# A change to a kernel

A Trainium2 kernel in Tile. Each change is traced through the code before it is run; then its result is given, and at the end why.

## The inputs

From the reference program:

~~~python
D_MODEL = 1024
BATCH = 1
SEQ = 512
DEPTH = 1
CHUNK = 64
N_META = 16
Q_BLOCK = 128
A_HEADS = 8
A_KV_HEADS = 2
A_HEAD_DIM = 64
IDX_HEADS = 8
IDX_DIM = 32
TOPK_MAX = 256
A_Q = A_HEADS * A_HEAD_DIM
A_KV = A_KV_HEADS * A_HEAD_DIM
IDX_Q = IDX_HEADS * IDX_DIM
A_COLS = A_Q + 2 * A_KV + IDX_Q + IDX_DIM + IDX_HEADS
R_HEADS = 8
R_HEAD_DIM = 64
R_WIDTH = R_HEADS * R_HEAD_DIM
W_LORA = 64
A_LORA = 64
G_LORA = 128
R_COLS = 3 * R_WIDTH + W_LORA + A_LORA + G_LORA
GN_EPS = 64e-5
GATE_COLS = 2 * D_MODEL
IN_COLS = A_COLS + R_COLS + GATE_COLS
N_EXPERTS = 16
N_GROUPS = 4
EXPERTS_PER_GROUP = N_EXPERTS // N_GROUPS
TOP_K_EXPERTS = 2
D_EXPERT = 512
LN_EPS = 1e-5
ALPHA = (2 * DEPTH) ** 0.25
BETA = (8 * DEPTH) ** -0.25
kernel_name = 'hybrid_dsa_rwkv7_grouped_moe_deepnorm'
~~~

## The kernel

This version passes the check below. Parts that the changes do not touch are left out, as marked.

~~~python
import math
from contextlib import ExitStack
import concourse.bass as bass
import concourse.tile as tile
from concourse import mybir
from concourse._compat import with_exitstack
F32 = mybir.dt.float32
F32R = mybir.dt.float32r
I32 = mybir.dt.int32
AF = mybir.ActivationFunctionType
ALU = mybir.AluOpType
AX = mybir.AxisListType
PSUM = bass.MemoryType.PSUM
DRAM = bass.MemoryType.DRAM
D = 1024
KT = 8
T = 512
NM = 16
NTOK = T + NM
HA = NM + 256
NCH = 9
LN_EPS = 1e-5
GN_EPS = 64e-5
ALPHA = 2.0 ** 0.25
# ... lines 25 to 30 stand in the diff
TOPK = 128
INADM, PICKED, NOTSEL = -1e38, -3e38, -1e30
SD = math.exp(-0.5)
CG, CMU, CW0, CA0, CKK, CKA, CRK, CGG, CGB = 0, 16, 30, 34, 38, 42, 46, 50, 54
NCOL = 58
@with_exitstack
def trunk(ctx, tc, I, out, probe=None):
    nc = tc.nc
    V, A, G, PE, SP = nc.vector, nc.scalar, nc.gpsimd, nc.tensor, nc.sync
    probe = probe or (lambda *a: None)
    const = ctx.enter_context(tc.tile_pool(name="const", bufs=1))
    ps = ctx.enter_context(tc.tile_pool(name="ps", bufs=1, space=PSUM))
    dram = ctx.enter_context(tc.tile_pool(name="dram", bufs=1, space=DRAM))
    def bank(name, tag="ps"):
        return ps.tile([128, 512], F32, name=name, tag=tag, bufs=BANKS[tag])
    jp = const.tile([128, 128], I32, name="jp")
    G.iota(jp, pattern=[[1, 128]], base=0, channel_multiplier=-1)
    ident = const.tile([128, 128], F32, name="ident")
    V.tensor_scalar(ident, jp, 0.0, None, op0=ALU.is_equal)
    tp = const.tile([128, 2, 64], I32, name="tp")
    G.iota(tp, pattern=[[0, 2], [1, 64]], base=0, channel_multiplier=-1)
    gmask = const.tile([128, 2, 64], F32, name="gmask")
    for h in range(2):
        hs = slice(h * 64, h * 64 + 64)
        V.tensor_scalar(gmask[hs, 0, :], tp[hs, 0, :], float(-64 * h), None, op0=ALU.is_ge)
        V.tensor_scalar(gmask[hs, 1, :], tp[hs, 1, :], float(-64 * h), None, op0=ALU.is_gt)
    bones = const.tile([128, 128], F32, name="bones")
    V.memset(bones, 0.0)
    V.memset(bones[0:64, 0:64], 1.0)
    V.memset(bones[64:128, 64:128], 1.0)
    rmask = const.tile([128, NCH, 64], F32, name="rmask")
    V.memset(rmask, 1.0)
    V.memset(rmask[:, :, 0:1], 0.0)
    wr = const.tile([128, KT, NE], F32, name="wr")
# ... lines 65 to 68 left out
    V.tensor_scalar(lower, jp, 0.0, None, op0=ALU.is_gt)
    dec16 = const.tile([128, NE], F32, name="dec16")
    G.iota(dec16, pattern=[[-1, NE]], base=NE, channel_multiplier=0, allow_small_or_imprecise_dtypes=True)
    tok1 = const.tile([128, 4], F32, name="tok1")
    G.iota(tok1, pattern=[[128, 4]], base=1, channel_multiplier=1, allow_small_or_imprecise_dtypes=True)
    slotr = const.tile([128, 128], F32, name="slotr")
    G.iota(slotr, pattern=[[1, 128]], base=0, channel_multiplier=0, allow_small_or_imprecise_dtypes=True)
    sdat = const.tile([128, 4, NE, 2], F32, name="sdat")
    dummy = const.tile([128, 1], F32, name="dummy")
    G.iota(dummy, pattern=[[0, 1]], base=T + 1, channel_multiplier=1, allow_small_or_imprecise_dtypes=True)
# ... lines 79 to 83 left out
    wst = ctx.enter_context(tc.tile_pool(name="wst", bufs=2))
# ... lines 85 to 91 left out
    cols = const.tile([128, NCOL], F32, name="cols")
# ... lines 93 to 99 left out
    def rstd_of(dst, var, eps, n):
        V.tensor_scalar(dst, var, eps, None, op0=ALU.add)
        G.tensor_tensor(dst, dst, nhalf[:n, 0:dst.shape[-1]], op=ALU.pow)
    def normalize(pool, x, n, eng):
        st = pool.tile([128, 2, 6], F32, name="bst", bufs=2)
        for j in range(2):
            V.bn_stats(st[:n, j, :], x[:n, j * 512:(j + 1) * 512])
        mv = pool.tile([128, 4], F32, name="bmv", bufs=2)
        V.bn_aggr(mv[:n, 0:2], st[:n])
        rstd_of(mv[:n, 2:3], mv[:n, 1:2], LN_EPS, n)
        if eng is A:
            V.scalar_tensor_tensor(mv[:n, 3:4], mv[:n, 0:1], -1.0, mv[:n, 2:3], op0=ALU.mult, op1=ALU.mult)
            A.activation(x[:n], x[:n], AF.Identity, scale=mv[:n, 2:3], bias=mv[:n, 3:4])
        else:
            V.tensor_scalar(x[:n], x[:n], mv[:n, 0:1], mv[:n, 2:3], op0=ALU.subtract, op1=ALU.mult)
    xts = {}
    for i in (0, 4, 1, 2, 3):
        xts[i] = xin.tile([128, D], F32, name="xt", bufs=5)
        SP.dma_start(xts[i][:NM if i == 4 else 128], I["meta"] if i == 4 else I["x"][i * 128:(i + 1) * 128, :])
# ... lines 119 to 121 left out
    A.dma_start(cols, I["cols"])
    for i in (0, 4, 1, 2, 3):
        n = NM if i == 4 else 128
# ... lines 125 to 127 left out
        (V if i == 4 else G).tensor_add(xt[:n], xt[:n], lnb[:n])
        if i == 4:
            p = bank("tr")
            pv = p.rearrange("p (k t) -> p k t", k=32)[:, 0:KT, :]
            for k in range(KT):
                PE.transpose(pv[:, k, :], xt[:n, k * 128:(k + 1) * 128], ident[:n, :n])
            A.activation(hthi[:, :, 0:NM], pv, AF.Copy)
            V.tensor_tensor(htlo[:, :, 0:NM], pv, hthi[:, :, 0:NM], op=ALU.subtract)
        else:
            SP.dma_start(h_dram[i * 128:(i + 1) * 128, :], xt)
            for half in range(2):
                p = bank("tr")
                pv = p.rearrange("p (k t) -> p k t", k=4)
                for k in range(4):
                    kk = half * 4 + k
                    PE.transpose(pv[:, k, :], xt[:, kk * 128:(kk + 1) * 128], ident)
                sl = (slice(None), slice(half * 4, half * 4 + 4), slice(NM + i * 128, NM + (i + 1) * 128))
                A.activation(hthi[sl], pv, AF.Copy)
                V.tensor_tensor(htlo[sl], pv, hthi[sl], op=ALU.subtract)
    acc_dram = dram.tile([T + 128, D], F32, name="acc_dram")
    zt = xin.tile([128, D], F32, name="zt", tag="xt", bufs=5)
    G.memset(zt, 0.0)
# ... lines 150 to 171 stand in the diff
        pa, pb = bank("pa", "acc"), bank("pb", "acc")
        proj(pa[:, 0:HA], hi, lo, 0, HA)
        proj(pb[:, 0:256], hi, lo, HA, NTOK)
        return pa[:, 0:HA], pb[:, 0:256]
    def proj_real(t):
        hi, lo = wtile(t)
        pa = bank("pa", "acc")
        proj(pa, hi, lo, NM, NTOK)
        return pa
    rkstack = hts.enter_context(ExitStack())
    rk = rkstack.enter_context(tc.tile_pool(name="rk", bufs=1))
    rt = rkstack.enter_context(tc.tile_pool(name="rt", bufs=1))
    omm = const.tile([128, 14], F32, name="omm")
    V.tensor_scalar(omm, cols[:, CMU:CMU + 14], -1.0, 1.0, op0=ALU.mult, op1=ALU.add)
    hcol = const.tile([128, 24], F32, name="hcol")
    V.tensor_scalar(hcol[:, 0:8], cols[:, CW0:CW0 + 8], 0.5, None, op0=ALU.mult)
    V.tensor_scalar(hcol[:, 8:12], cols[:, CKA:CKA + 4], 0.5, None, op0=ALU.mult)
    V.tensor_scalar(hcol[:, 12:16], cols[:, CKA:CKA + 4], -0.5, 1.0, op0=ALU.mult, op1=ALU.add)
    V.tensor_scalar(hcol[:, 16:20], cols[:, CKK:CKK + 4], -1.0, None, op0=ALU.mult)
    V.tensor_scalar(hcol[:, 20:24], cols[:, CKK:CKK + 4], 0.5, None, op0=ALU.mult)
    hsel = const.tile([128, 32], F32, name="hsel")
    V.memset(hsel, 0.0)
    V.memset(hsel[0:64, 0:1], 1.0)
    V.memset(hsel[64:128, 1:2], 1.0)
    waup = const.tile([128, 512], F32, name="waup")
# ... lines 197 to 296 stand in the diff
        V.scalar_tensor_tensor(bk[:, :, 0:64], sq, hcol[:, 20 + p:21 + p], e2, op0=ALU.mult, op1=ALU.mult)
# ... lines 298 to 337 stand in the diff
        for b in range(2):
            bs = slice(b * 32, b * 32 + 32)
            SP.dma_start(rho[b * Q:b * Q + Q], H.ssc.rearrange("h c t -> (h c) t")[:, bs])
            SP.dma_start(lp[b * Q:b * Q + Q], lsc[:, bs, bs])
        V.reciprocal(rho[:NQ], rho[:NQ])
        mt = rk.tile([128, 32, 32], F32, name="mt")
        G.memset(mt, 0.0)
        G.memset(mt.rearrange("p a b -> p (a b)")[:, 0:1024:33], 1.0)
        tmp = rk.tile([128, 256], F32, name="tmp")
        V.tensor_tensor(lp[:NQ], lp[:NQ], rho[:NQ].unsqueeze(2).to_broadcast([NQ, 32, 32]), op=ALU.mult)
        for s in range(31):
            n_, m_ = 31 - s, s + 1
            tv = tmp[:NQ, 0:n_ * m_].rearrange("p (a b) -> p a b", a=n_)
            V.tensor_tensor(tv, lp[:NQ, s, s + 1:32].unsqueeze(2).to_broadcast([NQ, n_, m_]),
                            mt[:NQ, s, 0:m_].unsqueeze(1).to_broadcast([NQ, n_, m_]), op=ALU.mult)
# ... lines 353 to 360 stand in the diff
        SP.dma_start(pm1[0:32], msc.rearrange("q j s -> j q s"))
        for b in range(2):
            SP.dma_start(gq[b * 32:b * 32 + 32, :, 64 + b * 32:96 + b * 32],
                         fsc[b * Q:b * Q + Q].rearrange("q s t -> s q t"))
        for q0 in range(0, Q, 16):
            m = min(16, Q - q0)
            b = bank("pmg").rearrange("p (q s) -> p q s", q=16)
            for q in range(m):
                PE.matmul(b[32:64, q, :], gq[0:32, q0 + q, 96:128], pm1[0:32, q0 + q, :], start=True, stop=True)
            A.activation(pm1[32:64, q0:q0 + m], b[32:64, 0:m], AF.Copy)
        for q0 in range(0, Q, 16):
            m = min(16, Q - q0)
            b = bank("pmh").rearrange("p (q s) -> p q s", q=16)
# ... lines 374 to 430 stand in the diff
                PE.matmul(yb[h % 2][ts, h // 2, :], rav[hs, h // 2, c, 0:64], ds[hs, h // 2, :],
# ... lines 432 to 476 stand in the diff
        proj(b[0:40, 0:t1 - t0], wihi, wilo, t0, t1, 40)
        A.activation(kw[0:40, t0:t1], b[0:40, 0:t1 - t0], AF.Copy)
    kir = sel.tile([128, NTOK], F32, name="kir")
    for r in range(4):
        A.dma_start(kir[32 * r:32 * r + 32], kw[0:32])
    wtm = sel.tile([128, 4, 8], F32, name="wtm")
    b = bank("pwi")
    for i in range(4):
        PE.transpose(b[:, 8 * i:8 * i + 8], kw[32:40, NM + i * 128:NM + i * 128 + 128], ident[32:40, 32:40])
    V.tensor_copy(wtm, b.rearrange("p (i h) -> p i h", h=8)[:, 0:4, :])
    qit = sel.tile([128, 2, T], F32, name="qit")
# ... lines 488 to 494 stand in the diff
        A.activation(qt[:, t, :], pa, AF.Copy)
    kt_ = qk.tile([128, NTOK], F32, name="kt_")
    vt = qk.tile([128, NTOK], F32, name="vt", tag="gst", bufs=2)
    for t, dst in ((20, kt_), (21, vt)):
        pa, pb = proj_all(t)
        A.activation(dst[:, 0:HA], pa, AF.Copy)
        A.activation(dst[:, HA:NTOK], pb, AF.Copy)
    vtm = qk.tile([128, 5, 128], F32, name="vtm")
    b = bank("pv")
    for j in range(4):
        PE.transpose(b[:, j * 128:(j + 1) * 128], vt[:, j * 128:(j + 1) * 128], ident)
    V.tensor_copy(vtm[:, 0:4, :], b.rearrange("p (j f) -> p j f", j=4))
# ... lines 507 to 512 stand in the diff
    biases = []
    def select(i):
        n = NM + 128 * (i + 1)
        acc = sel.tile([128, n], F32, name="acc%d" % i)
        for h in range(8):
            g, r = divmod(h, 4)
            for t0, t1 in segs(i):
                b = bank("psc", "at")
                PE.matmul(b[:, 0:t1 - t0], qit[32 * r:32 * r + 32, g, i * 128:i * 128 + 128],
                          kir[32 * r:32 * r + 32, t0:t1], start=True, stop=True)
                rl = sel.tile([128, NTOK], F32, name="rl", bufs=2)
                A.activation(rl[:, 0:t1 - t0], b[:, 0:t1 - t0], AF.Relu)
                if h == 0:
                    V.tensor_scalar(acc[:, t0:t1], rl[:, 0:t1 - t0], wtm[:, i, 0:1], None, op0=ALU.mult)
                else:
                    V.scalar_tensor_tensor(acc[:, t0:t1], rl[:, 0:t1 - t0], wtm[:, i, h:h + 1], acc[:, t0:t1],
                                           op0=ALU.mult, op1=ALU.add)
        G.memset(acc[0:64, n - 64:n], INADM)
        m8 = sel.tile([128, 8], F32, name="m8", bufs=2)
        for _ in range(TOPK // 8):
            V.max(m8, acc[:, 0:n])
            V.match_replace(acc[:, 0:n], m8, acc[:, 0:n], PICKED)
        V.tensor_scalar(acc, acc, PICKED, NOTSEL, op0=ALU.is_gt, op1=ALU.mult)
        G.memset(acc[0:64, n - 64:n], NOTSEL)
        biases.append(acc)
# ... lines 538 to 556 stand in the diff
    atstack = hts.enter_context(ExitStack())
    at = atstack.enter_context(tc.tile_pool(name="at", bufs=1, reuse_waits="tile"))
    oahi = mgp.tile([128, 4, T], F32R, name="oahi")
    oalo = mgp.tile([128, 4, T], F32R, name="oalo")
    def attend(i):
        n = NM + 128 * (i + 1)
        S = at.tile([128, 8, NTOK], F32, name="S", bufs=2)
        mx = at.tile([128, 16], F32, name="mx", bufs=2)
        sm = at.tile([128, 16], F32, name="sm", bufs=2)
        for t in range(4):
            for g in range(2):
                h = t + 4 * g
                for si, (t0, t1) in enumerate(segs(i)):
                    b = bank("psq", "at")
                    PE.matmul(b[:, 0:t1 - t0], qt[g * 64:g * 64 + 64, t, i * 128:(i + 1) * 128],
                              kt_[g * 64:g * 64 + 64, t0:t1], start=True, stop=True)
                    V.tensor_tensor_reduce(S[:, h, t0:t1], b[:, 0:t1 - t0], biases[i][:, t0:t1], 0.125,
                                           mx[:, h:h + 1] if si else -3e38, ALU.add, ALU.max, mx[:, h:h + 1])
                V.tensor_scalar(mx[:, 8 + h:9 + h], mx[:, h:h + 1], -1.0, None, op0=ALU.mult)
                A.activation(S[:, h, 0:n], S[:, h, 0:n], AF.Exp, bias=mx[:, 8 + h:9 + h], accum_out=sm[:, h:h + 1])
                V.reciprocal(sm[:, 8 + h:9 + h], sm[:, h:h + 1])
                V.tensor_scalar(S[:, h, 0:n], S[:, h, 0:n], sm[:, 8 + h:9 + h], None, op0=ALU.mult)
        o = bank("po")
        for j in range(i + 2):
            kk = 128 if j <= i else NM
            pT = at.tile([128, 8, 128], F32, name="pT", bufs=3)
            for g in range(2):
                b = bank("ppt")
                for t in range(4):
                    PE.transpose(b[0:kk, t * 128:(t + 1) * 128], S[:, 4 * g + t, j * 128:j * 128 + kk], ident)
                bv = b[0:kk].rearrange("p (h q) -> p h q", h=4)
                if g:
                    V.tensor_copy(pT[0:kk, 4:8], bv)
                else:
                    A.activation(pT[0:kk, 0:4], bv, AF.Copy)
            for g in range(2):
                PE.matmul(o[g * 64:g * 64 + 64, :], vtm[0:kk, j, g * 64:g * 64 + 64],
                          pT[0:kk, 4 * g:4 * g + 4, :], start=(j == 0), stop=(j == i + 1))
        ov = o.rearrange("p (h q) -> p h q", h=4)
        A.activation(oahi[:, :, i * 128:(i + 1) * 128], ov, AF.Copy)
        V.tensor_tensor(oalo[:, :, i * 128:(i + 1) * 128], ov, oahi[:, :, i * 128:(i + 1) * 128], op=ALU.subtract)
# ... lines 598 to 601 left out
    V.tensor_scalar(hbg, cols[:, CG:CG + 16], 0.5, None, op0=ALU.mult)
    for t in range(16):
        pa = proj_real(22 + t)
        gs_ = qk.tile([128, T], F32, name="gs_", tag="gst", bufs=2)
        c = 8 * (t % 2) + t // 2
        A.activation(gs_, pa, AF.Tanh, scale=0.5, bias=hbg[:, c:c + 1])
        SP.dma_start(g_dram[t], gs_)
# ... lines 609 to 611 left out
    A.activation(obhi, obt, AF.Copy)
    G.tensor_tensor(oblo, obt, obhi, op=ALU.subtract)
# ... lines 614 to 619 left out
    def fetch(k):
        for _ in range(k):
# ... lines 622 to 625 left out
            SP.dma_start(r, I["we"][e, c])
# ... lines 627 to 630 left out
    mthi = mtp.tile([128, KT, T], F32R, name="mthi")
    mtlo = mtp.tile([128, KT, T], F32R, name="mtlo")
    mg2s = ctx.enter_context(ExitStack())
    mg2 = mg2s.enter_context(tc.tile_pool(name="mg2", bufs=1, reuse_waits="tile"))
    for d in range(KT):
        gts = []
        for g in range(2):
            gt_ = mg2.tile([128, T], F32, name="gt%d" % g, bufs=2)
            SP.dma_start(gt_, g_dram[2 * d + g])
            gts.append(gt_)
        hi, lo = wtile(38 + d)
        ms = []
        for g, (xh, xl) in enumerate(((oahi, oalo), (obhi, oblo))):
# ... lines 644 to 650 stand in the diff
        V.scalar_tensor_tensor(mtlo[:, d, :], gts[0], 0.5, mthi[:, d, :], op0=ALU.mult, op1=ALU.subtract)
    mg2s.close()
    mgs.close()
    front = ctx.enter_context(ExitStack())
    po = front.enter_context(tc.tile_pool(name="po", bufs=1, reuse_waits="tile"))
    SP.dma_start(wr, I["w_router"])
    SP.dma_start(brt, I["b_router"].partition_broadcast(128))
    l1g, l1b = [po.tile([128, D], F32, name=n) for n in ("l1g", "l1b")]
    SP.dma_start(l1g, I["ln1_g"].partition_broadcast(128))
    SP.dma_start(l1b, I["ln1_b"].partition_broadcast(128))
    fetch(RA)
    hxs = []
    for i in range(4):
        hx = po.tile([128, D], F32, name="hx", bufs=4)
        SP.dma_start(hx, h_dram[i * 128:(i + 1) * 128, :])
        hxs.append(hx)
    x1_dram = dram.tile([T, D], F32, name="x1_dram")
    def route(i, hx):
        normalize(po, hx, 128, A)
        V.tensor_mul(hx, hx, l1g)
        (V if i == 3 else G).tensor_add(hx, hx, l1b)
        SP.dma_start(x1_dram[i * 128:(i + 1) * 128, :], hx)
        ax = wst.tile([128, D], F32, name="ax", tag="wraw", bufs=3)
        A.activation(ax, hx, AF.Copy, scale=ALPHA)
        SP.dma_start(acc_dram[i * 128:(i + 1) * 128, :], ax)
        probe("x1%d" % i, hx)
        xt_ = po.tile([128, KT, 128], F32, name="x1t", bufs=1)
        for hh in range(2):
            b = bank("pxt")
            for k in range(4):
                PE.transpose(b[:, k * 128:(k + 1) * 128], hx[:, (hh * 4 + k) * 128:(hh * 4 + k + 1) * 128], ident)
            A.activation(xt_[:, hh * 4:hh * 4 + 4, :], b.rearrange("p (k t) -> p k t", k=4), AF.Copy)
        b = bank("plg")
        for k in range(KT):
            PE.matmul(b[:, 0:NE], xt_[:, k, :], wr[:, k, :], start=(k == 0), stop=(k == KT - 1))
# ... lines 686 to 688 left out
        V.tensor_tensor(sl.rearrange("p g j -> p (g j)"), s, brt, op=ALU.add)
# ... lines 690 to 709 left out
        V.tensor_tensor(sm, s, mk, op=ALU.mult)
# ... lines 711 to 728 left out
    for u in range(8):
        r = wst.tile([128, D], F32, name="wraw", bufs=3)
        SP.dma_start(r, I["w_t"][46 + u])
        hi = po.tile([128, 2, 512], F32R, name="woh", bufs=5)
        lo = po.tile([128, 2, 512], F32R, name="wol", bufs=5)
        rv = r.rearrange("p (k f) -> p k f", k=2)
        A.activation(hi, rv, AF.Copy)
        V.tensor_tensor(lo, rv, hi, op=ALU.subtract)
        wos.append((hi, lo))
        if u == 3 or u == 7:
            hh = u // 4
            cs_ = slice(hh * 512, hh * 512 + 512)
            for i in range(4):
                b = bank("pmx", "acc")
                for k in range(KT):
                    hi, lo = wos[4 * hh + k // 2]
                    for j, (x, w) in enumerate(((mthi, hi), (mthi, lo), (mtlo, hi))):
                        PE.matmul(b, x[:, k, i * 128:(i + 1) * 128], w[:, k % 2, :],
                                  start=(k == 0 and j == 0), stop=(k == KT - 1 and j == 2))
                V.scalar_tensor_tensor(hxs[i][:, cs_], hxs[i][:, cs_], ALPHA, b, op0=ALU.mult, op1=ALU.add)
                if hh:
                    route(i, hxs[i])
    probe("sdat", sdat.rearrange("p i e c -> p (i e c)"))
# ... lines 752 to 754 left out
    me = moe.enter_context(tc.tile_pool(name="me", bufs=2, reuse_waits="tile"))
    rings[1] = moe.enter_context(tc.tile_pool(name="mwb", bufs=1, reuse_waits="tile"))
    xgs = [me.tile([128, D], F32, name="xg%d" % j, bufs=1) for j in range(2)]
    for t in xgs:
        G.memset(t, 0.0)
# ... lines 760 to 762 left out
    def slots(e):
# ... lines 764 to 767 left out
            PE.matmul(b[:, 0:2], oh[:, i, :], sdat[:, i, e, :], start=(i == 0), stop=(i == 3))
        sd = me.tile([128, 4], F32, name="sd")
        V.tensor_copy(sd[:, 0:2], b[:, 0:2])
        V.tensor_copy(gate[:, e:e + 1], sd[:, 1:2])
        V.tensor_scalar(sd[:, 2:3], sd[:, 0:1], 0.0, OOB, op0=ALU.is_equal, op1=ALU.mult)
# ... lines 773 to 784 stand in the diff
                             in_offset=bass.IndirectOffsetOnAxis(ap=gix[:, e:e + 1], axis=0),
                             bounds_check=T - 1, oob_is_err=False)
        xh = me.tile([128, KT, 128], F32R, name="xh")
        xl = me.tile([128, KT, 128], F32R, name="xl")
        for hh in range(2):
            b = bank("pet")
            for k in range(4):
                PE.transpose(b[:, k * 128:(k + 1) * 128], xg_[:, (hh * 4 + k) * 128:(hh * 4 + k + 1) * 128], ident)
            bv = b.rearrange("p (k t) -> p k t", k=4)
            A.activation(xh[:, hh * 4:hh * 4 + 4, :], bv, AF.Copy)
            V.tensor_tensor(xl[:, hh * 4:hh * 4 + 4, :], bv, xh[:, hh * 4:hh * 4 + 4, :], op=ALU.subtract)
        return xh, xl
    def up(e, w, xhl):
        xh, xl = xhl
# ... lines 799 to 811 stand in the diff
        A.activation(hid, h1, AF.Silu)
        V.scalar_tensor_tensor(hid, hid, gate[:, e:e + 1], h3, op0=ALU.mult, op1=ALU.mult)
        b = bank("pht")
        for k in range(4):
            PE.transpose(b[:, k * 128:(k + 1) * 128], hid[:, k * 128:(k + 1) * 128], ident)
        hh_ = me.tile([128, 4, 128], F32R, name="hh_")
        hl_ = me.tile([128, 4, 128], F32R, name="hl_")
        bv = b.rearrange("p (k t) -> p k t", k=4)
        A.activation(hh_, bv, AF.Copy)
        V.tensor_tensor(hl_, bv, hh_, op=ALU.subtract)
        return hh_, hl_
    def down(e, hhl):
        hh_, hl_ = hhl
        yb_ = [bank("py0"), bank("py1")]
        for c in range(2):
# ... lines 827 to 837 stand in the diff
            A.activation(y[:, hh * 512:hh * 512 + 512], yb_[hh], AF.Copy)
        G.indirect_dma_start(out=acc_dram[:, :],
                             out_offset=bass.IndirectOffsetOnAxis(ap=six[:, e:e + 1], axis=0),
                             in_=y, in_offset=None, compute_op=ALU.add)
    fetch(RB)
# ... lines 843 to 860 left out
    with tc.tile_pool(name="fin", bufs=1) as fin:
        l2g, l2b = [fin.tile([128, D], F32, name=n) for n in ("l2g", "l2b")]
        SP.dma_start(l2g, I["ln2_g"].partition_broadcast(128))
        SP.dma_start(l2b, I["ln2_b"].partition_broadcast(128))
        for i in range(4):
            z = fin.tile([128, D], F32, name="z", bufs=4)
            SP.dma_start(z, acc_dram[i * 128:(i + 1) * 128, :])
# ... lines 868 to 870 left out
            SP.dma_start(out[i * 128:(i + 1) * 128, :], z)
    over = nc.values_load(cnti[0:1, 0:1], min_val=0, max_val=T)
    with tc.If(over > CAP):
        with tc.tile_pool(name="fb", bufs=1) as fb, tc.tile_pool(name="fw", bufs=2) as fw:
            xT = fb.tile([128, KT, T], F32, name="fxT")
            ya = fb.tile([128, 4, D], F32, name="fya")
            G.memset(ya, 0.0)
            g2, b2 = [fb.tile([128, D], F32, name=n) for n in ("fg2", "fb2")]
            SP.dma_start(g2, I["ln2_g"].partition_broadcast(128))
# ... lines 880 to 895 left out
            with tc.For_i(0, NE, 1) as ev:
# ... lines 897 to 900 left out
                for i in range(4):
                    hb = [bank("fh1", "acc"), bank("fh3", "acc")]
# ... lines 903 to 934 left out
def _layout(inp):
# ... lines 936 to 956 left out
    cols = [_tiles(a["b_gate"][0], 16), _tiles(mu[1536:1664], 1), _tiles(mu[1664:1792], 1),
# ... lines 958 to 990 left out
~~~

## The check

Each version is built for the chip and then run in the instruction-level simulator with its race detector on. The run must end, and the outputs must be finite and agree with the reference within bounds. A version can fail by a data race, a semaphore race, a deadlock, NaN or inf, wrong values, a read of memory that it has not written, or a refusal by the build. The simulator fills memory that was never written with NaN and refuses most reads of bytes that still belong to an earlier tile. Tile gives a tile its slot at its first write; tiles of one tag take their slots in the order in which the code first writes them, while other ready work may be reordered; a deadlock over slots is found when the kernel is built. The race detector takes semaphore waits and drains, with what follows from them, as order. Queue order serves between TensorE's matmuls and transposes, except in the row-tile case below; on another engine it does not order a compute instruction's write after an earlier compute instruction's read, whatever the distance. It also counts as data races, when nothing orders them, two engines on one PSUM bank and 32-partition quadrant, reads included; two matmuls from different row tiles of one tiling mode into one bank and quadrant; and two Pool instructions in which different Q7 cores both read or both write the same 16 partitions, the cores being counted from each operand's start partition. A wait on an engine's compute instruction covers its earlier compute instructions. Most reads of SBUF or PSUM bytes last written under another tensor's name are refused, padding included.

## Change 1, to the kernel above

~~~diff
--- before.py
+++ after.py
@@ -25,6 +25,8 @@
 NE = 16
 BANKS = {"acc": 2, "ps": 4, "at": 2}
 RA, RB = 8, 8
+UB = 3
+WB = 4
 CAP = 128
 BIG = 1e4
 OOB = 100000.0
@@ -150,22 +152,28 @@
     G.dma_start(acc_dram[T:T + 128, :], zt)
     xstack.close()
     raws = {}
+    def split(src, eng):
+        hi = wst.tile([128, 512], F32R, name="whi", bufs=WB)
+        lo = wst.tile([128, 512], F32R, name="wlo", bufs=WB)
+        A.activation(hi, src, AF.Copy)
+        eng.tensor_tensor(lo, src, hi, op=ALU.subtract)
+        return hi, lo
     def wtile(t):
         if t not in raws:
             r = wst.tile([128, KT * 128], F32, name="wraw", bufs=3)
             SP.dma_start(r, I["w_t"][t])
             raws[t] = r
         r = raws.pop(t)
-        hi = wst.tile([128, KT, 128], F32R, name="whi", bufs=2)
-        lo = wst.tile([128, KT, 128], F32R, name="wlo", bufs=2)
-        rv = r.rearrange("p (k c) -> p k c", k=KT)
-        A.activation(hi, rv, AF.Copy)
-        G.tensor_tensor(lo, rv, hi, op=ALU.subtract)
-        return hi, lo
+        hs, ls = [], []
+        for half in range(2):
+            h, l = split(r[:, half * 512:half * 512 + 512], G)
+            hs.append(h.rearrange("p (k c) -> p k c", k=4))
+            ls.append(l.rearrange("p (k c) -> p k c", k=4))
+        return hs, ls
     def proj(dst, hi, lo, t0, t1, m=128):
         for k in range(KT):
             for j, (w, x) in enumerate(((hi, hthi), (hi, htlo), (lo, hthi))):
-                PE.matmul(dst, w[:, k, 0:m], x[:, k, t0:t1],
+                PE.matmul(dst, w[k // 4][:, k % 4, 0:m], x[:, k, t0:t1],
                           start=(k == 0 and j == 0), stop=(k == KT - 1 and j == 2))
     def proj_all(t):
         hi, lo = wtile(t)
@@ -197,100 +205,88 @@
     A.dma_start(waup, I["waup"])
     gup = const.tile([128, 512], F32, name="gup")
     A.dma_start(gup, I["gup"])
-    u_dram = dram.tile([12, 128, 257], F32, name="u_dram")
-    def project(t, spill):
+    def project(t):
         pa, pb = proj_all(t)
-        ua = rt.tile([128, 1 + HA], F32, name="ua", bufs=2)
-        V.memset(ua[:, 0:1], 0.0)
-        A.activation(ua[:, 1:1 + HA], pa, AF.Copy)
-        ub = rt.tile([128, 257], F32, name="ub", bufs=2)
-        V.tensor_copy(ub[:, 0:1], ua[:, HA:HA + 1])
-        A.activation(ub[:, 1:257], pb, AF.Copy)
-        if spill is not None:
-            SP.dma_start(u_dram[spill], ub)
-        return ua, ub
+        u = rt.tile([128, 1 + NTOK], F32, name="u", bufs=UB)
+        V.memset(u[:, 0:1], 0.0)
+        A.activation(u[:, 1:1 + HA], pa, AF.Copy)
+        A.activation(u[:, 1 + HA:1 + NTOK], pb, AF.Copy)
+        return u
     def shift(u, j, parts):
-        n = u.shape[-1] - 1
-        t1 = rt.tile([128, HA], F32, name="t1", bufs=1)
-        V.tensor_scalar(t1[:, 0:n], u[:, 1:1 + n], omm[:, j:j + 1], None, op0=ALU.mult)
+        t1 = rt.tile([128, NTOK], F32, name="t1", bufs=1)
+        V.tensor_scalar(t1, u[:, 1:1 + NTOK], omm[:, j:j + 1], None, op0=ALU.mult)
         mu = cols[:, CMU + j:CMU + j + 1]
         for dst, a, b in parts:
             V.scalar_tensor_tensor(dst, u[:, a:b], mu, t1[:, a:b], op0=ALU.mult, op1=ALU.add)
     xs = rk.tile([128, NTOK], F32, name="xs")
-    ua, ub = project(2, None)
-    shift(ua, 0, [(xs[:, 0:HA], 0, HA)])
-    shift(ub, 0, [(xs[:, HA:NTOK], 0, 256)])
+    shift(project(2), 0, [(xs, 0, NTOK)])
     A.activation(xs[0:64, :], xs[0:64, :], AF.Tanh)
     xg = rk.tile([128, T], F32, name="xg")
-    ua, ub = project(3, None)
-    shift(ua, 1, [(xg[:, 0:256], NM, HA)])
-    shift(ub, 1, [(xg[:, 256:512], 0, 256)])
+    shift(project(3), 1, [(xg, NM, NTOK)])
     A.activation(xg, xg, AF.Tanh, scale=0.5)
     V.tensor_scalar(xg, xg, 0.5, 0.5, op0=ALU.mult, op1=ALU.add)
     obt = qk.tile([128, 4, T], F32, name="obt")
     class Half:
         pass
+    W = NCH * 64
+    Q = 4 * NCH
+    NQ = 2 * Q
     def open_half(hf):
         H = Half()
         H.hf = hf
-        H.n = 5 - hf
-        H.r0 = 1 - hf
-        H.w = H.n * 64
-        H.rav = rk.tile([128, 4, H.n, 192], F32, name="rav")
-        H.gram = rk.tile([128, 8, H.n, 128], F32, name="gram")
-        H.bkt = rk.tile([128, H.n, 512], F32, name="bkt")
-        H.avt = rk.tile([128, H.n, 512], F32, name="avt")
-        H.dc = rk.tile([128, 4, H.n], F32, name="dc", bufs=2)
-        H.ssc = dram.tile([8, H.n, 64], F32, name="ssc", tag="ssc%d" % hf)
+        H.rav = rk.tile([128, 2, NCH, 192], F32, name="rav")
+        H.gram = rk.tile([128, 4, NCH, 128], F32, name="gram")
+        H.bkt = rk.tile([128, NCH, 256], F32, name="bkt")
+        H.avt = rk.tile([128, NCH, 256], F32, name="avt")
+        H.dc = rk.tile([128, 2, NCH], F32, name="dc")
+        H.ssc = dram.tile([4, NCH, 64], F32, name="ssc%d" % hf)
         return H
     def fl(t):
         return t.rearrange("p c t -> p (c t)")
     def pair_ops(H, p, us):
-        hf, n, w = H.hf, H.n, H.w
+        pl = p % 2
         cp = slice(p * 128, (p + 1) * 128)
-        o = 64 if hf == 0 else 0
-        nn = HA if hf == 0 else 256
-        rv = H.rav[:, p]
+        cl = slice(pl * 128, (pl + 1) * 128)
+        rv = H.rav[:, pl]
         def T3(name):
-            return rt.tile([128, n, 64], F32, name=name)
+            return rt.tile([128, NCH, 64], F32, name=name)
         def parts(dst):
-            if hf:
-                return [(dst, 0, 256)]
-            return [(dst[:, 0, 0:NM], 0, NM), (dst[:, 1:5, :], NM, HA)]
+            return [(dst[:, 0, 0:NM], 0, NM), (dst[:, 1:NCH, :], NM, NTOK)]
         sg, ta = T3("sg"), T3("ta")
         for dst, ro, cb, pad in ((sg, 0, p, -1.0), (ta, 64, 4 + p, 0.0)):
-            b = bank("pwa")
-            PE.matmul(b[:, 0:nn], waup[ro:ro + 64, cp], xs[ro:ro + 64, (0 if hf == 0 else HA):(HA if hf == 0 else NTOK)],
-                      start=True, stop=True)
-            if hf == 0:
-                G.memset(dst[:, 0, NM:64], pad)
-                A.activation(dst[:, 0, 0:NM], b[:, 0:NM], AF.Tanh, scale=0.5, bias=hcol[:, cb:cb + 1])
-            A.activation(fl(dst)[:, o:w], b[:, nn - 256:nn], AF.Tanh, scale=0.5, bias=hcol[:, cb:cb + 1])
+            G.memset(dst[:, 0, NM:64], pad)
+            for t0, t1 in ((0, HA), (HA, NTOK)):
+                b = bank("pwa")
+                PE.matmul(b[:, 0:t1 - t0], waup[ro:ro + 64, cp], xs[ro:ro + 64, t0:t1], start=True, stop=True)
+                if t0 == 0:
+                    A.activation(dst[:, 0, 0:NM], b[:, 0:NM], AF.Tanh, scale=0.5, bias=hcol[:, cb:cb + 1])
+                A.activation(fl(dst)[:, 64 + max(t0 - NM, 0):48 + t1], b[:, t1 - t0 - 256:t1 - t0], AF.Tanh, scale=0.5,
+                             bias=hcol[:, cb:cb + 1])
         V.tensor_scalar(fl(sg), fl(sg), 0.5, 0.5, op0=ALU.mult, op1=ALU.add)
         cs = T3("cs")
-        V.tensor_tensor_scan(fl(cs), fl(rmask)[:, 0:w], fl(sg), 0.0, op0=ALU.mult, op1=ALU.add)
-        A.activation(H.dc[:, p, :], cs[:, :, 63], AF.Exp, scale=-SD)
-        ct = rt.tile([128, n], F32, name="ct", bufs=2)
+        V.tensor_tensor_scan(fl(cs), fl(rmask), fl(sg), 0.0, op0=ALU.mult, op1=ALU.add)
+        A.activation(H.dc[:, pl, :], cs[:, :, 63], AF.Exp, scale=-SD)
+        ct = rt.tile([128, NCH], F32, name="ct", bufs=2)
         V.tensor_copy(ct, cs[:, :, 63])
-        V.tensor_tensor(cs, cs, ct.unsqueeze(2).to_broadcast([128, n, 64]), op=ALU.subtract)
-        bk = rt.tile([128, n, 128], F32, name="bk")
+        V.tensor_tensor(cs, cs, ct.unsqueeze(2).to_broadcast([128, NCH, 64]), op=ALU.subtract)
+        bk = rt.tile([128, NCH, 128], F32, name="bk")
         e2 = bk[:, :, 64:128]
         A.activation(e2, cs, AF.Exp, scale=SD)
         A.activation(rv[:, :, 0:64], cs, AF.Exp, scale=-SD)
         V.tensor_tensor(fl(sg), fl(cs), fl(sg), op=ALU.subtract)
         A.activation(rv[:, :, 64:128], sg, AF.Exp, scale=-SD)
         kf, rf, sq = T3("kf"), T3("rf"), T3("sq")
-        if hf == 0:
-            G.memset(kf[:, 0, NM:64], 0.0)
-            G.memset(rf[:, 0, :], 0.0)
-            G.memset(rv[:, 0, 128 + NM:192], 0.0)
-        shift(us[0](), 2 + p, parts(kf if hf == 0 else fl(kf)))
+        G.memset(kf[:, 0, NM:64], 0.0)
+        G.memset(rf[:, 0, NM:64], 0.0)
+        G.memset(rv[:, 0, 128 + NM:192], 0.0)
+        shift(us[0](), 2 + p, parts(kf))
         A.activation(fl(sq), fl(kf), AF.Square, scale=cols[:, CKK + p:CKK + p + 1])
-        b = bank("pss")
-        PE.matmul(b[0:32, 0:w], hsel, fl(sq), start=True, stop=True)
-        ss = rt.tile([32, 320], F32, name="ss")
-        V.tensor_scalar(ss[0:2, 0:w], b[0:2, 0:w], 1e-24, None, op0=ALU.max)
-        SP.dma_start(H.ssc[2 * p:2 * p + 2].rearrange("h c t -> h (c t)"), ss[0:2, 0:w])
+        ss = rt.tile([32, W], F32, name="ss", tag="cs")
+        for t0, t1 in ((0, 320), (320, W)):
+            b = bank("pss")
+            PE.matmul(b[0:32, 0:t1 - t0], hsel, fl(sq)[:, t0:t1], start=True, stop=True)
+            V.tensor_scalar(ss[0:2, t0:t1], b[0:2, 0:t1 - t0], 1e-24, None, op0=ALU.max)
+        SP.dma_start(H.ssc[2 * pl:2 * pl + 2].rearrange("h c t -> h (c t)"), ss[0:2])
         V.scalar_tensor_tensor(rv[:, :, 64:128], kf, hcol[:, 16 + p:17 + p], rv[:, :, 64:128],
                                op0=ALU.mult, op1=ALU.mult)
         V.scalar_tensor_tensor(fl(sq), fl(ta), 1.0, fl(kf), op0=ALU.add, op1=ALU.mult)
@@ -298,40 +294,34 @@
         V.tensor_scalar(fl(ta), fl(ta), hcol[:, 8 + p:9 + p], hcol[:, 12 + p:13 + p], op0=ALU.mult, op1=ALU.add)
         G.tensor_mul(fl(kf), fl(kf), fl(ta))
         G.tensor_mul(bk[:, :, 64:128], kf, e2)
-        if hf:
-            shift(us[1](), 6 + p, [(fl(rf), 0, 256)])
-        else:
-            shift(us[1](), 6 + p, [(rf[:, 1:5, :], NM, HA)])
+        shift(us[1](), 6 + p, parts(rf))
         G.tensor_mul(rv[:, :, 0:64], rf, rv[:, :, 0:64])
-        V.scalar_tensor_tensor(fl(rf)[:, o:w], fl(rf)[:, o:w], cols[:, CRK + p:CRK + p + 1],
-                               fl(kf)[:, o:w], op0=ALU.mult, op1=ALU.mult)
+        V.scalar_tensor_tensor(fl(rf)[:, 64:W], fl(rf)[:, 64:W], cols[:, CRK + p:CRK + p + 1],
+                               fl(kf)[:, 64:W], op0=ALU.mult, op1=ALU.mult)
         shift(us[2](), 10 + p, parts(rv[:, :, 128:192]))
-        for c0 in range(0, n, 4):
-            m = min(4, n - c0)
+        for c0 in range(0, NCH, 4):
+            m = min(4, NCH - c0)
             for h in range(2):
                 hs = slice(h * 64, h * 64 + 64)
                 b = bank("pgr").rearrange("p (c t) -> p c t", c=4)
                 for c in range(m):
                     PE.matmul(b[:, c, :], bk[hs, c0 + c, :], rv[hs, c0 + c, 0:128], start=True, stop=True)
-                V.tensor_tensor(H.gram[:, 2 * p + h, c0:c0 + m, :], b[:, 0:m, :],
+                V.tensor_tensor(H.gram[:, 2 * pl + h, c0:c0 + m, :], b[:, 0:m, :],
                                 gmask.rearrange("p a t -> p (a t)").unsqueeze(1).to_broadcast([128, m, 128]),
                                 op=ALU.mult)
             for src, dst, so in ((bk, H.bkt, 0), (rv, H.avt, 64)):
                 b = bank("ptm").rearrange("p (c t) -> p c t", c=4)
                 for c in range(m):
                     PE.transpose(b[:, c, :], src[:, c0 + c, so:so + 128], ident)
-                A.activation(dst[:, c0:c0 + m, cp], b[:, 0:m, :], AF.Copy)
+                A.activation(dst[:, c0:c0 + m, cl], b[:, 0:m, :], AF.Copy)
         b = bank("pbn")
-        PE.matmul(b[:, 0:256], bones, fl(rf)[:, o:w], start=True, stop=True)
-        V.tensor_tensor(rv[:, n - 4:n, 128:192], b[:, 0:256].rearrange("p (c t) -> p c t", c=4),
-                        rv[:, n - 4:n, 128:192], op=ALU.mult)
-    def core(H, S):
-        hf, n, r0 = H.hf, H.n, H.r0
-        gram, bkt, avt, rav = H.gram, H.bkt, H.avt, H.rav
-        Q = 8 * n
-        NQ = 2 * Q
+        PE.matmul(b, bones, fl(rf)[:, 64:W], start=True, stop=True)
+        V.tensor_tensor(rv[:, 1:NCH, 128:192], b.rearrange("p (c t) -> p c t", c=8), rv[:, 1:NCH, 128:192], op=ALU.mult)
+    def solve(H):
+        hf = H.hf
+        gram, avt, rav = H.gram, H.avt, H.rav
         gq = gram.rearrange("p h c f -> p (h c) f")
-        lsc = dram.tile([Q, 64, 64], F32, name="lsc", tag="lsc%d" % hf)
+        lsc = dram.tile([Q, 64, 64], F32, name="lsc%d" % hf)
         lp = rk.tile([128, 32, 32], F32, name="lp")
         rho = rk.tile([128, 32], F32, name="rho")
         SP.dma_start(lsc.rearrange("q s t -> s q t"), gq[0:64, :, 64:128])
@@ -353,8 +343,8 @@
             V.tensor_tensor(mt[:NQ, s + 1:32, 0:m_], mt[:NQ, s + 1:32, 0:m_], tv, op=ALU.add)
         V.tensor_tensor(mt[:NQ], mt[:NQ], rho[:NQ].unsqueeze(2).to_broadcast([NQ, 32, 32]), op=ALU.mult)
         V.tensor_copy(lp[:NQ].rearrange("p s t -> p t s"), mt[:NQ])
-        fsc = dram.tile([NQ, 32, 32], F32, name="fsc", tag="fsc%d" % hf)
-        msc = dram.tile([Q, 32, 32], F32, name="msc", tag="msc%d" % hf)
+        fsc = dram.tile([NQ, 32, 32], F32, name="fsc%d" % hf)
+        msc = dram.tile([Q, 32, 32], F32, name="msc%d" % hf)
         SP.dma_start(msc, mt[0:Q])
         SP.dma_start(fsc, lp[:NQ])
         pm1 = rk.tile([64, Q, 32], F32, name="pm1", tag="mt")
@@ -374,57 +364,61 @@
             for q in range(m):
                 PE.matmul(b[0:32, q, :], pm1[32:64, q0 + q, :], gq[32:64, q0 + q, 96:128], start=True, stop=True)
             A.activation(gq[0:32, q0:q0 + m, 96:128], b[0:32, 0:m], AF.Copy)
-        for g in range(2):
-            b = bank("pwt").rearrange("p (a c t) -> p a c t", a=2, c=4)
-            for a in range(2):
-                for h in range(2):
-                    hh = 4 * g + 2 * a + h
-                    for c in range(4):
-                        PE.matmul(b[h * 64:h * 64 + 64, a, c, :], avt[0:64, r0 + c, hh * 64:hh * 64 + 64],
-                                  gram[0:64, hh, r0 + c, 64:128], start=True, stop=True)
-            A.activation(rav[:, 2 * g:2 * g + 2, r0:n, 64:128], b, AF.Copy)
-        for c in range(n):
-            b = bank("px")
-            for h in range(8):
-                PE.matmul(b[0:64, h * 64:h * 64 + 64], gram[64:128, h, c, 64:128], avt[64:128, c, h * 64:h * 64 + 64],
-                          start=True, stop=True)
-            x0 = rk.tile([64, 512], F32, name="x0", tag="lp")
-            A.activation(x0, b[0:64], AF.Copy)
-            b = bank("pu")
-            for h in range(8):
-                PE.matmul(b[0:64, h * 64:h * 64 + 64], gram[0:64, h, c, 64:128], x0[:, h * 64:h * 64 + 64],
-                          start=True, stop=True)
-            A.activation(avt[0:64, c, :], b[0:64], AF.Copy)
+        for c0 in range(0, NCH, 2):
+            m = min(2, NCH - c0)
+            b = bank("px").rearrange("p (c h f) -> p c h f", c=2, h=4)
+            for c in range(m):
+                for h in range(4):
+                    PE.matmul(b[0:64, c, h, :], gram[64:128, h, c0 + c, 64:128], avt[64:128, c0 + c, h * 64:h * 64 + 64],
+                              start=True, stop=True)
+            x0 = rk.tile([64, 2, 4, 64], F32, name="x0", tag="lp")
+            A.activation(x0[:, 0:m], b[0:64, 0:m], AF.Copy)
+            if c0 == 0:
+                for a in range(2):
+                    bw = bank("pwt").rearrange("p (c t) -> p c t", c=8)
+                    for h in range(2):
+                        hh = 2 * a + h
+                        for c in range(8):
+                            PE.matmul(bw[h * 64:h * 64 + 64, c, :], avt[0:64, 1 + c, hh * 64:hh * 64 + 64],
+                                      gram[0:64, hh, 1 + c, 64:128], start=True, stop=True)
+                    A.activation(rav[:, a, 1:NCH, 64:128], bw, AF.Copy)
+            b = bank("pu").rearrange("p (c h f) -> p c h f", c=2, h=4)
+            for c in range(m):
+                for h in range(4):
+                    PE.matmul(b[0:64, c, h, :], gram[0:64, h, c0 + c, 64:128], x0[:, c, h, :], start=True, stop=True)
+            A.activation(avt[0:64, c0:c0 + m, :], b[0:64, 0:m].rearrange("p c h f -> p c (h f)"), AF.Copy)
+    def chain(H):
+        hf = H.hf
+        gram, bkt, avt, rav = H.gram, H.bkt, H.avt, H.rav
+        S = None
         yb = None
-        for c in range(n):
-            real = c >= r0
-            if real:
-                ds = rt.tile([128, 4, 64], F32, name="ds", bufs=2)
-                V.tensor_tensor(ds, S, H.dc[:, :, c].unsqueeze(2).to_broadcast([128, 4, 64]), op=ALU.mult)
-                av = avt[0:64, c, :].rearrange("p (a b f) -> p a b f", a=4, b=2)
-                for h in range(2):
-                    hs = slice(h * 64, h * 64 + 64)
-                    b = bank("pcu").rearrange("p (a f) -> p a f", a=8)[0:64, 0:4, :]
-                    for pp in range(4):
-                        PE.matmul(b[:, pp, :], rav[hs, pp, c, 64:128], ds[hs, pp, :], start=True, stop=True)
-                    V.tensor_tensor(av[:, :, h, :], b, av[:, :, h, :], op=ALU.add)
-            if not (hf and c == n - 1):
-                b = bank("pcs").rearrange("p (a f) -> p a f", a=8)[:, 0:4, :]
-                for h in range(8):
+        for c in range(NCH):
+            if c:
+                ds = rt.tile([128, 2, 64], F32, name="ds", bufs=2)
+                V.tensor_tensor(ds, S, H.dc[:, :, c].unsqueeze(2).to_broadcast([128, 2, 64]), op=ALU.mult)
+                b = bank("pcu")[0:64, 0:256]
+                for h in range(4):
+                    hs = slice((h % 2) * 64, (h % 2) * 64 + 64)
+                    PE.matmul(b[:, h * 64:h * 64 + 64], rav[hs, h // 2, c, 64:128], ds[hs, h // 2, :],
+                              start=True, stop=True)
+                V.tensor_tensor(avt[0:64, c, :], b, avt[0:64, c, :], op=ALU.add)
+            if c < NCH - 1:
+                b = bank("pcs").rearrange("p (a f) -> p a f", a=8)[:, 0:2, :]
+                for h in range(4):
                     PE.matmul(b[(h % 2) * 64:(h % 2) * 64 + 64, h // 2, :], bkt[:, c, h * 64:h * 64 + 64],
                               avt[:, c, h * 64:h * 64 + 64], start=True, stop=True)
-                S = rk.tile([128, 4, 64], F32, name="S", bufs=2)
-                if real:
+                S = rk.tile([128, 2, 64], F32, name="S", bufs=2)
+                if c:
                     V.tensor_tensor(S, b, ds, op=ALU.add)
                 else:
                     V.tensor_copy(S, b)
-            if not real:
+            if not c:
                 continue
-            cr = c - r0
+            cr = c - 1
             if cr % 2 == 0:
-                yb = [bank("pcy").rearrange("p (a f) -> p a f", a=8)[:, 0:4, :] for _ in range(2)]
+                yb = [bank("pcy").rearrange("p (a f) -> p a f", a=8)[:, 0:2, :] for _ in range(2)]
             ts = slice((cr % 2) * 64, (cr % 2) * 64 + 64)
-            for h in range(8):
+            for h in range(4):
                 hs = slice((h % 2) * 64, (h % 2) * 64 + 64)
                 PE.matmul(yb[h % 2][ts, h // 2, :], gram[:, h, c, 0:64], avt[:, c, h * 64:h * 64 + 64],
                           start=True, stop=False)
@@ -432,45 +426,47 @@
                           start=False, stop=True)
             if cr % 2 == 0:
                 continue
-            i = hf * 2 + cr // 2
-            st = rt.tile([128, 8, 6], F32, name="gst", bufs=2)
-            mv = rt.tile([128, 24], F32, name="gmv", bufs=2)
-            for h in range(8):
+            i = cr // 2
+            st = rt.tile([128, 4, 6], F32, name="gst", bufs=2)
+            mv = rt.tile([128, 12], F32, name="gmv", bufs=2)
+            for h in range(4):
                 V.bn_stats(st[:, h, :], yb[h % 2][:, h // 2, :])
                 V.bn_aggr(mv[:, 2 * h:2 * h + 2], st[:, h, :])
-            rstd_of(mv[:, 16:24], mv[:, 1:16:2], GN_EPS, 128)
-            ytm = rt.tile([128, 512], F32, name="ytm", bufs=1)
-            for h in range(8):
+            rstd_of(mv[:, 8:12], mv[:, 1:8:2], GN_EPS, 128)
+            ytm = rt.tile([128, 256], F32, name="ytm", bufs=1)
+            for h in range(4):
                 V.tensor_scalar(ytm[:, h * 64:h * 64 + 64], yb[h % 2][:, h // 2, :],
-                                mv[:, 2 * h:2 * h + 1], mv[:, 16 + h:17 + h], op0=ALU.subtract, op1=ALU.mult)
+                                mv[:, 2 * h:2 * h + 1], mv[:, 8 + h:9 + h], op0=ALU.subtract, op1=ALU.mult)
             b = bank("pyt")
-            for p in range(4):
-                PE.transpose(b[:, p * 128:(p + 1) * 128], ytm[:, p * 128:(p + 1) * 128], ident)
-            for p in range(4):
-                A.activation(obt[:, p, i * 128:(i + 1) * 128], b[:, p * 128:(p + 1) * 128], AF.Identity,
+            for pl in range(2):
+                PE.transpose(b[:, pl * 128:(pl + 1) * 128], ytm[:, pl * 128:(pl + 1) * 128], ident)
+            for pl in range(2):
+                p = 2 * hf + pl
+                A.activation(obt[:, p, i * 128:(i + 1) * 128], b[:, pl * 128:(pl + 1) * 128], AF.Identity,
                              scale=cols[:, CGG + p:CGG + p + 1], bias=cols[:, CGB + p:CGB + p + 1])
-        for p in range(4):
-            y = obt[:, p, hf * 256:hf * 256 + 256]
-            yc = y.rearrange("p (c t) -> p c t", c=4)
-            G.tensor_add(yc, yc, rav[:, p, r0:n, 128:192])
+        for pl in range(2):
+            p = 2 * hf + pl
+            y = obt[:, p, :]
+            yc = y.rearrange("p (c t) -> p c t", c=8)
+            G.tensor_add(yc, yc, rav[:, pl, 1:NCH, 128:192])
             b = bank("pg")
-            PE.matmul(b[:, 0:256], gup[:, p * 128:(p + 1) * 128], xg[:, hf * 256:hf * 256 + 256], start=True, stop=True)
-            V.tensor_tensor(y, y, b[:, 0:256], op=ALU.mult)
-        return S
-    HA_ = open_half(0)
-    for p in range(4):
-        us = []
-        for j in range(3):
-            def get(j=j):
-                return project(4 + 3 * p + j, 3 * p + j)[0]
-            us.append(get)
-        pair_ops(HA_, p, us)
+            PE.matmul(b, gup[:, p * 128:(p + 1) * 128], xg, start=True, stop=True)
+            V.tensor_tensor(y, y, b, op=ALU.mult)
+    def pair(H, p):
+        us = [lambda j=j: project(4 + 3 * p + j) for j in range(3)]
+        pair_ops(H, p, us)
+    H = open_half(0)
+    pair(H, 0)
+    pair(H, 1)
+    solve(H)
     wir = wst.tile([128, KT, 40], F32, name="wir", tag="wraw", bufs=3)
     SP.dma_start(wir, I["w_i"])
-    wihi = wst.tile([128, KT, 40], F32R, name="wihi", tag="whi", bufs=2)
-    wilo = wst.tile([128, KT, 40], F32R, name="wilo", tag="wlo", bufs=2)
-    A.activation(wihi, wir, AF.Copy)
-    V.tensor_tensor(wilo, wir, wihi, op=ALU.subtract)
+    wihi = [wst.tile([128, 4, 40], F32R, name="wihi", tag="whi", bufs=WB) for _ in range(2)]
+    wilo = [wst.tile([128, 4, 40], F32R, name="wilo", tag="wlo", bufs=WB) for _ in range(2)]
+    for half in range(2):
+        wv = wir[:, half * 4:half * 4 + 4, :]
+        A.activation(wihi[half], wv, AF.Copy)
+        V.tensor_tensor(wilo[half], wv, wihi[half], op=ALU.subtract)
     kw = sel.tile([64, NTOK], F32, name="kw", tag="rl", bufs=2)
     for t0, t1 in ((0, HA), (HA, NTOK)):
         b = bank("pi", "acc")
@@ -488,7 +484,6 @@
     for g in range(2):
         pa = proj_real(g)
         A.activation(qit[:, g, :], pa, AF.Copy)
-    S = core(HA_, None)
     qt = qk.tile([128, 4, T], F32, name="qt")
     for t in range(4):
         pa = proj_real(16 + t)
@@ -507,6 +502,14 @@
     b = bank("pv")
     PE.transpose(b[0:NM, 0:128], vt[:, 512:NTOK], ident)
     V.tensor_copy(vtm[0:NM, 4, :], b[0:NM, 0:128])
+    chain(H)
+    H = open_half(1)
+    pair(H, 2)
+    pair(H, 3)
+    solve(H)
+    chain(H)
+    for p in range(4):
+        probe("ob%d" % p, obt[:, p, :])
     def segs(i):
         n = NM + 128 * (i + 1)
         return [(0, n)] if n <= 512 else [(0, HA), (HA, n)]
@@ -538,19 +541,6 @@
         probe("bias%d" % i, acc)
     for i in range(4):
         select(i)
-    HB_ = open_half(1)
-    for p in range(4):
-        us = []
-        for j in range(3):
-            def get(j=j):
-                u = rt.tile([128, 257], F32, name="ul", tag="ua", bufs=2)
-                SP.dma_start(u, u_dram[3 * p + j])
-                return u
-            us.append(get)
-        pair_ops(HB_, p, us)
-    core(HB_, S)
-    for p in range(4):
-        probe("ob%d" % p, obt[:, p, :])
     rkstack.close()
     mgs = ctx.enter_context(ExitStack())
     mgp = mgs.enter_context(tc.tile_pool(name="mgp", bufs=1, side="right", reuse_waits="tile"))
@@ -644,7 +634,7 @@
             b = bank("pbr", "acc")
             for k in range(4):
                 for j, (w, x) in enumerate(((hi, xh), (hi, xl), (lo, xh))):
-                    PE.matmul(b, w[:, 4 * g + k, :], x[:, k, :], start=(k == 0 and j == 0), stop=(k == 3 and j == 2))
+                    PE.matmul(b, w[g][:, k, :], x[:, k, :], start=(k == 0 and j == 0), stop=(k == 3 and j == 2))
             V.scalar_tensor_tensor(gts[g], gts[g], 1.0, b, op0=ALU.add, op1=ALU.mult)
         G.tensor_add(gts[0], gts[0], gts[1])
         A.activation(mthi[:, d, :], gts[0], AF.Copy, scale=0.5)
@@ -773,12 +763,6 @@
         V.scalar_tensor_tensor(gix[:, e:e + 1], sd[:, 0:1], -1.0, sd[:, 2:3], op0=ALU.add, op1=ALU.add)
         V.tensor_scalar(sd[:, 3:4], sd[:, 0:1], 0.0, dummy, op0=ALU.is_equal, op1=ALU.mult)
         V.scalar_tensor_tensor(six[:, e:e + 1], sd[:, 0:1], -1.0, sd[:, 3:4], op0=ALU.add, op1=ALU.add)
-    def split(src, eng):
-        hi = wst.tile([128, 1024], F32R, name="ehi", tag="whi", bufs=2)
-        lo = wst.tile([128, 1024], F32R, name="elo", tag="wlo", bufs=2)
-        A.activation(hi, src, AF.Copy)
-        eng.tensor_tensor(lo, src, hi, op=ALU.subtract)
-        return hi, lo
     def prep(e):
         xg_ = xgs[e % 2]
         G.indirect_dma_start(out=xg_, out_offset=None, in_=x1_dram[:, :],
@@ -799,13 +783,11 @@
         hb = bank("ph%d" % w, "acc")
         for c in range(2):
             r = ring.pop((e, 2 * w + c))
-            for u in range(2):
-                hi, lo = split(r[:, u * 1024:(u + 1) * 1024], G if (u and c and w) else V)
-                for k in range(2):
-                    kk = 4 * c + 2 * u + k
-                    for j, (x, ww) in enumerate(((xh, hi), (xh, lo), (xl, hi))):
-                        PE.matmul(hb, x[:, kk, :], ww[:, k * 512:(k + 1) * 512],
-                                  start=(kk == 0 and j == 0), stop=(kk == KT - 1 and j == 2))
+            for k in range(4):
+                hi, lo = split(r[:, k * 512:k * 512 + 512], G if k == 2 else V)
+                kk = 4 * c + k
+                for j, (x, ww) in enumerate(((xh, hi), (xl, hi), (xh, lo))):
+                    PE.matmul(hb, x[:, kk, :], ww, start=(kk == 0 and j == 0), stop=(kk == KT - 1 and j == 2))
         return hb
     def hidden(e, h1, h3):
         hid = me.tile([128, 512], F32, name="hid", bufs=1)
@@ -827,11 +809,10 @@
             r = ring.pop((e, 4 + c))
             for k in range(2):
                 kk = 2 * c + k
-                hi, lo = split(r[:, k * 1024:(k + 1) * 1024], G if (k and c) else V)
                 for hh in range(2):
-                    ws = slice(hh * 512, hh * 512 + 512)
-                    for j, (x, ww) in enumerate(((hh_, hi), (hh_, lo), (hl_, hi))):
-                        PE.matmul(yb_[hh], x[:, kk, :], ww[:, ws],
+                    hi, lo = split(r[:, k * 1024 + hh * 512:k * 1024 + hh * 512 + 512], G if hh and k else V)
+                    for j, (x, ww) in enumerate(((hh_, hi), (hl_, hi), (hh_, lo))):
+                        PE.matmul(yb_[hh], x[:, kk, :], ww,
                                   start=(kk == 0 and j == 0), stop=(kk == 3 and j == 2))
         y = wst.tile([128, D], F32, name="y", tag="wraw", bufs=3)
         for hh in range(2):
~~~

### Trace

1. The hunks, in order.
- Constants: `UB = 3`, `WB = 4`.
- `split` moves up and works on [128,512] halves, tags whi/wlo with bufs 4; `wtile` returns lists; `proj` indexes `w[k // 4][:, k % 4]`.
- `u_dram` goes; `project` builds one `u` [128,529], bufs 3; `shift` covers 528 columns.
- `open_half` splits by head pair: 4 heads, 9 chunks, `W`=576, `Q`=36, `NQ`=72.
- `pair_ops`: two pwa banks per target, two pss banks, `ss` on tag "cs", `rf` memset narrowed, pbn at 512 columns.
- `core` splits into `solve` and `chain`; px/pu pack two chunks per bank; pwt moves inside the `c0 == 0` trip.
- `chain`: pcu becomes one bank for four heads; pcs, pcy and the group norm shrink to four heads.
- `wihi`/`wilo` become lists of two.
- Call order: both halves run before `select`.
- pbr indexes `w[g][:, k, :]`; `up` and `down` split per 512 columns.

2. Weight halves. `r` is [128, 8·128]; half 0 holds k=0..3 and half 1 holds k=4..7, so k=5 reads `w[1][:, 1]`, the old `w[:, 5]`. `wtile` holds two whi and two wlo tiles at once against 4 slots each. `wihi` likewise holds two. Bytes: 4×2 KiB per tag equals the old 2×4 KiB. In pbr, `w[g][:, k]` is the old `4*g+k`. Indices match.

3. `project` and `shift`. `u[:, 0]` is memset, 1..272 come from `pa`, 273..528 from `pb`: all 529 columns are written. `u[:, a:b]` is the previous token and `t1[:, a:b]` the current one. For `xg`, a=16, b=528 gives 512 columns. `parts` sends 0..16 to chunk 0 and 16..528 to chunks 1..8, 512 elements. Each `u` is consumed by its `shift` before the next is needed.

4. The pwa loop. Segment (0,272): destination `64:320`, source `b[:, 16:272]`, 256 wide. Segment (272,528): destination `320:576`, source `b[:, 0:256]`. With chunk 0's 0:16 and the pad 16:64, all 576 columns are written. Each bank receives one matmul and only ScalarE reads it.

5. `ss` on tag "cs". The pool `rt` has bufs=1, so `ss` needs the slot of `cs`. Is a reader of `cs` placed behind the first write of `ss`? The last readers are the two Exp activations and `V.tensor_tensor(fl(sg), fl(cs), fl(sg), ...)`, all before `ss` and none dependent on it. The next pair's `cs` scan waits for the DMA of `ss[0:2]`, which waits on nothing later. Both tiles are 2304 bytes per partition. Columns 0:320 and 320:576 of rows 0:2 are written before the DMA reads them. No slot cycle forms.

6. `rf`. The memset covers `[:, 0, 16:64]` and `parts(rf)` now writes `[:, 0, 0:16]`, so `G.tensor_mul(rv[:, :, 0:64], rf, ...)` reads only written bytes. Chunk 0's `rv[..., 0:64]` and `gram[..., 0:64]` become non-zero, but their readers in `chain` lie after `if not c: continue`. pbn reads `64:576`, 512 columns, one full bank.

7. The gram loop: c0=0,4,8 with m=4,4,1. `bank("pgr")` is taken inside `for h`, so the two row tiles `hs` write separate tiles. The transposes use all 128 rows.

8. `solve`. `rho` and `lp` take rows 0:36 and 36:72 by DMA; vector work runs on `[:72]` from partition 0. `ssc` is [4,9,64], 36 rows. The q0 loops run 0,16,32 with m=16,16,4. In each px bank all matmuls contract over partitions 64:128; in pu and pwt all contract over 0:64. Each bank has one row tile. Does pwt read `avt[0:64, 1..8]` before pu overwrites it? It stands in trip c0=0 before the first `A.activation(avt[0:64, c0:c0 + m, :], ...)`, so it reads the original values, and Tile orders the later writes after those reads. Trip c0=8 has m=1 and touches only `x0[:, 0:1]`. Tag "ps" in trip 0 takes px, pwt, pwt, pu, each released by its own copy: 4 slots suffice.

9. `chain`, the pcu bank. Old code: `b = bank("pcu")` inside `for h in range(2)`, all matmuls of a bank on one `hs`. New code: `b = bank("pcu")[0:64, 0:256]` once, then
`PE.matmul(b[:, h * 64:h * 64 + 64], rav[hs, h // 2, c, 64:128], ds[hs, h // 2, :], start=True, stop=True)`.
Trip c=1:
- h=0: operands on partitions 0:64, output partitions 0:64, columns 0:64.
- h=1: operands on 64:128, output partitions 0:64, columns 64:128.
- h=2: operands on 0:64, columns 128:192.
- h=3: operands on 64:128, columns 192:256.

All four have K=64 and M=64, one tiling mode. The row tile alternates between 0 and 64, while every output lies in quadrants 0 and 1 of one bank. Is anything between h=0 and h=1 an ordering? They are adjacent TensorE instructions with disjoint outputs. Both wait only on `ds` and on `rav` from `solve`, and no other engine's instruction stands between them that the second waits for. Only queue order remains, and the check excludes queue order across row tiles. The removed per-`h` bank was what kept the two row tiles apart. This is a bank conflict, first at c=1 of half 0 and again at c=2..8 and in half 1.

10. The rest of `chain`. pcs contracts over all 128 partitions, so there is no row split. pcy keeps `yb[h % 2]`: the K=64 matmuls on `hs` go to the bank chosen by the same `h % 2`, one row tile per bank. Live "ps" tiles at c=2: two `yb`, then pcu, pcs and pyt, the last three each released by readers that wait on no later bank; 4 slots serve. `i = cr // 2` runs 0..3 and `p = 2*hf + pl` fills all of `obt`. `mv[:, 1:8:2]` is four variances into `8:12`. `S` starts at c=0 by a copy in each half, as the heads are independent.

11. Order and slots. `rav`, `gram`, `bkt`, `avt` and `dc` have one slot; half 1 writes them only after `chain(H)` in code order, so the releases come first. `select` reads `qit`, `kir` and `wtm`, written earlier.

12. Experts. `up`: kk=4c+k reads `r[:, k*512:...]`, the old `u*1024 + k*512`; start at kk=0, j=0 and stop at kk=7, j=2. `down`: offset `k*1024 + hh*512` as before, with two groups in two separate banks. The j order changes only the summation order.

13. Space. Per partition `rav` moves from 15360 to 13824 bytes and `gram`, `bkt`, `avt` shrink likewise. The `T3` tiles grow from 1280 to 2304 bytes, `bk` from 2560 to 4608, `u` from about 4.2 to 6.3 KiB. Several allocations stand in left-out lines, so the total cannot be formed.

14. Weighing. Indices, coverage of written bytes and slot cycles close in steps 2 to 8 and 10 to 12. Space stays open but shows no overflow in the printed lines. The pcu matmuls of step 9 come from alternating row tiles into one bank and quadrant with queue order alone, on every schedule. The forecast is a data race, a PSUM bank conflict between h=0 and h=1 at c=1 of the first `chain`.

Verdict before the run: it fails with a data race (chance of passing: 10 in 100).

### Result

The version failed with a data race.

~~~text
PsumBankConflict: PSUM bank conflict (core 0): PE WRITE(pcu_1816) and the earlier PE WRITE(pcu_1816) both use PSUM bank 0, partitions 0-31, and nothing orders them: the earlier instruction is PE instruction #1069 and engine PE is only synchronized with PE instructions through #1057. PSUM collision: two Tensor Engine matmuls from different row tiles (stationary operands at SBUF partitions 0 and 64, tiling mode 64x64) write the same PSUM bank quadrant (partitions 0-63 and 0-63) without ordering. The PE array runs different row tiles of one tiling mode concurrently; on trn2 this is NRT error 1004 (PSUM_COLLISION) at 4 or more fp32 columns per matmul and silently wrong sums at 1-2 columns.
Prior Instruction I-1817 :  PE Matmult wait:S[Activation_49]>=139 out=[dt.float32@pcu_1816_set:[[512, 64], [1, 64]]] in=[dt.float32@ds_1814_set:[[128, 64], [1, 64]], dt.float32@rav_429_set+256:[[3456, 64], [1, 64]]] start_tensor_calc=True stop_tensor_calc=True tile_size=(64, 64) tile_position=(0, 0) 
Current Instruction I-1818 :  PE Matmult out=[dt.float32@pcu_1816_set+64:[[512, 64], [1, 64]]] in=[dt.float32@ds_1814_set+8192:[[128, 64], [1, 64]], dt.float32@rav_429_set+221440:[[3456, 64], [1, 64]]] start_tensor_calc=True stop_tensor_calc=True tile_size=(64, 64) tile_position=(64, 0) 
~~~

## Trying a fix

Step 9 found this. `pcu_1816` is the single `bank("pcu")`; I-1817 and I-1818 are h=0 and h=1, stationary operands at partitions 0 and 64, with PE synchronized only through #1057. The repair gives each row tile its own bank.

~~~diff
--- before.py
+++ after.py
@@ -397,10 +397,11 @@
                 ds = rt.tile([128, 2, 64], F32, name="ds", bufs=2)
                 V.tensor_tensor(ds, S, H.dc[:, :, c].unsqueeze(2).to_broadcast([128, 2, 64]), op=ALU.mult)
-                b = bank("pcu")[0:64, 0:256]
-                for h in range(4):
-                    hs = slice((h % 2) * 64, (h % 2) * 64 + 64)
-                    PE.matmul(b[:, h * 64:h * 64 + 64], rav[hs, h // 2, c, 64:128], ds[hs, h // 2, :],
-                              start=True, stop=True)
-                V.tensor_tensor(avt[0:64, c, :], b, avt[0:64, c, :], op=ALU.add)
+                av = avt[0:64, c, :].rearrange("p (a b f) -> p a b f", a=2, b=2)
+                for h in range(2):
+                    hs = slice(h * 64, h * 64 + 64)
+                    b = bank("pcu").rearrange("p (a f) -> p a f", a=8)[0:64, 0:2, :]
+                    for pp in range(2):
+                        PE.matmul(b[:, pp, :], rav[hs, pp, c, 64:128], ds[hs, pp, :], start=True, stop=True)
+                    V.tensor_tensor(av[:, :, h, :], b, av[:, :, h, :], op=ALU.add)
             if c < NCH - 1:
                 b = bank("pcs").rearrange("p (a f) -> p a f", a=8)[:, 0:2, :]
~~~

Each pcu bank now receives two matmuls from one row tile, and head 2*pp+h still lands in its own 64 columns of `avt`. The new cost is one more "ps" tile per trip: with two `yb` held, both pcu tiles fit the 4 slots and each is released by its own add before later tiles need it. The remaining risk is a fault in `chain`, `select` or the experts that the early stop hid. Chance of passing: 88 in 100.

The patched version passed the check.

The run confirms that separate pcu banks remove the conflict and that no further fault shows in the simulator; the patched version was not run on a chip. The patch cures the fault: the two row tiles no longer write one PSUM tile. It gives up the part of the change that gathered four heads in one pcu bank with one add, and takes a second "ps" tile and a second add per chunk. No other printed place needs mending.

## Why change 1 failed

Matmuls from different row tiles of one tiling mode may not write one PSUM bank and quadrant at once, and software must order them. The rule is the message's, and also that of the Trainium skill, page "PSUM — Partial Sum Buffer". Before the change these lines were protected by taking `bank("pcu")` inside `for h in range(2)`.

A chip would be harmed too (not run): each matmul writes 64 fp32 columns, above the 4 from which that page reports error 1004.

The trace in hindsight. The forecast was right, and step 9 decided it.

One phrase in step 9 is too narrow: "Both wait only on `ds` and on `rav`". The first matmul also needs a free "ps" slot. The finding is unaffected.

Step 13 left space open because of left-out lines; the build succeeded, which settles it. The patched version differs from the failing one in the pcu block alone, and its pass agrees with the closures of steps 2 to 8 and 10 to 12 in the simulator.

To carry over. When a change packs several matmul outputs into one PSUM tile, list each matmul's operand start partition beside its output partitions. Matmuls from different row tiles of one tiling mode that write the same bank and quadrant need an order between them that is more than queue order, even at disjoint columns; separate PSUM tiles avoid the case.
